# A change to a kernel

A Trainium2 kernel in raw Bass for eight cores. Each change is traced through the code before it is run; then its result is given, and at the end why.

## The inputs

From the reference program:

~~~python
D_MODEL = 2048
BATCH = 1
SEQ = 256
DEPTH = 1
CHUNK = 64
N_META = 16
MIX_DIM = D_MODEL
MLA_HEADS = 8
D_NOPE = 128
D_ROPE = 64
D_QK = D_NOPE + D_ROPE
D_V = 128
Q_RANK = 384
KV_RANK = 512
ROPE_THETA = 10000.0
ATTN_DIM = MLA_HEADS * D_V
Q_BLOCK = 128
CONV_DIM = MIX_DIM - ATTN_DIM
CONV_WIDTH = 3
IN_DIM = Q_RANK + KV_RANK + D_ROPE + 3 * CONV_DIM
PEER_HEADS = 8
N_KEYS = 128
N_EXPERTS = N_KEYS * N_KEYS
D_KEY = 256
D_HALF = D_KEY // 2
PEER_TOPK = 16
PEER_BLOCK = 128
DEEPNORM_ALPHA = (2.0 * DEPTH) ** 0.25
DEEPNORM_BETA = (8.0 * DEPTH) ** -0.25
EPS = 1e-5
NEG_INF = -1e30
kernel_name = "hybrid_mla_shortconv_peer_deepnorm"
_drawn_inputs = setup_inputs
def setup_inputs(seed: int = 0) -> dict:
    key = jax.random.key(seed)
    ks = jax.random.split(key, 24)
    f32 = jnp.float32
    def nrm(k, shape, scale):
        return jax.random.normal(k, shape, f32) * scale
    def gain(k, shape):
        return 1.0 + 0.02 * jax.random.normal(k, shape, f32)
    return {
        "x": nrm(ks[0], (BATCH, SEQ, D_MODEL), 1.0),
        "meta_tokens": nrm(ks[1], (N_META, D_MODEL), 1.0),
        "ln0_g": gain(ks[2], (D_MODEL,)),
        "ln0_b": nrm(ks[3], (D_MODEL,), 0.02),
        "w_in": nrm(ks[4], (DEPTH, D_MODEL, IN_DIM), D_MODEL ** -0.5),
        "q_norm_g": gain(ks[5], (DEPTH, Q_RANK)),
        "kv_norm_g": gain(ks[6], (DEPTH, KV_RANK)),
        "w_uq": nrm(ks[7], (DEPTH, Q_RANK, MLA_HEADS * D_QK), Q_RANK ** -0.5),
        "w_ukv": nrm(ks[8], (DEPTH, KV_RANK, MLA_HEADS * (D_NOPE + D_V)), KV_RANK ** -0.5),
        "conv_w": nrm(ks[9], (DEPTH, CONV_WIDTH, CONV_DIM), CONV_WIDTH ** -0.5),
        "attn_out_g": gain(ks[10], (DEPTH, ATTN_DIM)),
        "conv_out_g": gain(ks[11], (DEPTH, CONV_DIM)),
        "w_o": nrm(ks[12], (DEPTH, MIX_DIM, D_MODEL), MIX_DIM ** -0.5 * DEEPNORM_BETA),
        "ln1_g": gain(ks[13], (DEPTH, D_MODEL)),
        "ln1_b": nrm(ks[14], (DEPTH, D_MODEL), 0.02),
        "peer_w_query": nrm(ks[15], (DEPTH, D_MODEL, PEER_HEADS * D_KEY), D_MODEL ** -0.5),
        "peer_sub_keys": nrm(ks[16], (DEPTH, 2, N_KEYS, D_HALF), D_HALF ** -0.5),
        "peer_u": nrm(ks[17], (DEPTH, N_EXPERTS, D_MODEL), D_MODEL ** -0.5),
        "peer_v": nrm(ks[18], (DEPTH, N_EXPERTS, D_MODEL), DEEPNORM_BETA),
        "ln2_g": gain(ks[19], (DEPTH, D_MODEL)),
        "ln2_b": nrm(ks[20], (DEPTH, D_MODEL), 0.02),
    }
def setup_inputs(seed=0):
    import zlib
    import numpy as np
    out = dict(_drawn_inputs(seed))
    spreads = {}
    factors = {}
    for name, (base, spread) in spreads.items():
        noise = np.random.default_rng([zlib.crc32(name.encode()), seed]).standard_normal(out[name].shape)
        drawn = base * np.exp(spread * noise) if base else spread * noise
        out[name] = __import__('jax').numpy.asarray(drawn.astype(out[name].dtype))
    for name, factor in factors.items():
        out[name] = (out[name] * factor).astype(out[name].dtype)
    return out
~~~

## The kernel

This version passes the check below. Parts that the changes do not touch are left out, as marked.

~~~python
from contextlib import ExitStack
import numpy as np
import concourse.bass as bass
from concourse import mybir
ALU = mybir.AluOpType
ACT = mybir.ActivationFunctionType
AX = mybir.AxisListType
F32 = mybir.dt.float32
U32 = mybir.dt.uint32
I32 = mybir.dt.int32
P = 128
CORES = 8
D = 2048
KT = D // P
SEQ, META = 256, 16
L = META + SEQ
T = SEQ // CORES
J = P // T
W = D // J
PREV = 2
HEADS, D_NOPE, D_ROPE, D_V = 8, 128, 64, 128
HALF = D_ROPE // 2
D_QK = D_NOPE + D_ROPE
Q_RANK, KV_RANK = 384, 512
QT, KVT = Q_RANK // P, KV_RANK // P
HPG = HEADS // J
CONV_DIM = 1024
CT = CONV_DIM // P
CONV_W = 3
CHUNK = 64
OFF_KR = Q_RANK + KV_RANK
OFF_B = OFF_KR + D_ROPE
OFF_C = OFF_B + CONV_DIM
OFF_H = OFF_C + CONV_DIM
PEER_HEADS, N_KEYS, D_HALF, TOPK = 8, 128, 128, 16
BATCHES = PEER_HEADS // J
TILES = BATCHES * TOPK
ALPHA = 2.0 ** 0.25
EPS = 1e-5
SCALE = float(D_QK) ** -0.5
NEG = -2.0 ** 100
THETA = 10000.0
KEY_TILES = [(0, P), (P, P), (2 * P, META)]
KV_W = KV_RANK + D_ROPE + Q_RANK
RING = 15
PAIRS = RING // 2
BN = 6
QUARTER_W = W // 4
MOST_W = W - QUARTER_W
WARM_MATMULS = 6
class Columns:
    def __init__(self, *fields):
        self.at, self.width = {}, 0
        for name, n in fields:
            self.at[name] = (self.width, n)
            self.width += n
    def cut(self, array, name, parts=P):
        lo, n = self.at[name]
        return array[0:parts, lo:lo + n]
EARLY = Columns(("ident", P), ("same_token", P), ("block_mask", J), ("ln0_gT", KT), ("ln0_bT", KT),
                ("conv_w", CT * CONV_W), ("conv_g", CT))
ROWS = Columns(("ln0_g", W), ("ln0_b", W), ("kv_g", KV_RANK), ("q_g", Q_RANK), ("attn_g", HPG * D_V), ("mask", L),
               ("ln1_g", W), ("ln1_b", W), ("ln2_g", W), ("ln2_b", W))
MIDDLE = Columns(("key_cos", 3 * HALF), ("key_sin", 3 * HALF), ("q_cos", HALF), ("q_sin", HALF),
                 ("iota", TOPK), ("sub_keys", 2 * N_KEYS))
SPREADS = [(lo, min(512, ROWS.width - lo)) for lo in range(0, ROWS.width, 512)]
ROW_PARTS = J * len(SPREADS)
def order_of_tokens(core):
    own = META + core * T
    first = list(range(own - PREV, own + T))
    return first + [p for p in list(range(META, L)) + list(range(META)) if p not in first]
def constants(core):
    pos = np.array(order_of_tokens(core))
    p = np.arange(P)
    inv = (1.0 / (np.float32(THETA) ** (np.arange(0, D_ROPE, 2, dtype=np.float32) / D_ROPE))).astype(np.float32)
    def tables(positions):
        ang = positions.astype(np.float32)[:, None] * inv[None, :]
        return np.cos(ang), np.sin(ang)
    key_cos, key_sin = np.zeros((2, P, 3, HALF), np.float32)
    for t, (lo, n) in enumerate(KEY_TILES):
        key_cos[:n, t], key_sin[:n, t] = tables(pos[lo:lo + n])
    q_cos, q_sin = tables(META + core * T + p % T)
    chunk = np.where(pos < META, 0, (pos - META) // CHUNK + 1)
    mask = np.where(chunk <= core * T // CHUNK + 1, 0.0, NEG)
    return {
        "ident": np.eye(P), "same_token": p[:, None] % T == p[None, :] % T,
        "block_mask": p[:, None] // T == np.arange(J)[None, :],
        "mask": np.broadcast_to(mask, (J, L)), "key_cos": key_cos.reshape(P, -1), "key_sin": key_sin.reshape(P, -1),
        "q_cos": q_cos, "q_sin": q_sin, "iota": np.broadcast_to(np.arange(TOPK), (P, TOPK)),
    }
X_ORDER = (2, 0, 1)
STREAM = ([("x", t) for t in X_ORDER]
          + [item for i in range(KT // 2) for item in (("ch", 2 * i), ("ch", 2 * i + 1), ("kvq", i))]
          + [("uq", k) for k in range(QT)] + [("b", k) for k in range(KT // 2)] + [("uk", k) for k in range(2)]
          + [("uv", k) for k in range(2)] + [("wo", k) for k in range(KT)] + [("pq", k) for k in range(KT)])
N_LOADS = len(STREAM)
LATE = (TILES - 2, TILES - 1)
KEPT, FIRST_OWNER, LAST_OWNER, PERIOD = 12, 8, 27, 3
ENTRIES = tuple(range(FIRST_OWNER, TILES))
OWNERS = tuple(g for g in ENTRIES if g < KEPT or g <= LAST_OWNER and (g - KEPT) % PERIOD < PERIOD - 1)
N_ENTRIES, N_OWNERS = len(ENTRIES), len(OWNERS)
KEPT_OWNERS = KEPT - FIRST_OWNER
FIRST_BATCH = TOPK - FIRST_OWNER
OWNER_SETS = (slice(0, KEPT_OWNERS), slice(KEPT_OWNERS, N_OWNERS, 2), slice(KEPT_OWNERS + 1, N_OWNERS, 2))
N_GROUPS = -(-N_ENTRIES // 4)
UNSKIPPED_DOTS = 6
ID0 = 8192.0
PLACE = {item: n for n, item in enumerate(STREAM)}
def build(nc, x_all, early_in, rows_in, middle_in, weights, peer_uv, out):
    ctx = ExitStack()
    def sb(name, shape, dt=F32):
        return ctx.enter_context(nc.sbuf_tensor(name, shape, dt))
    def sem(name):
        return ctx.enter_context(nc.semaphore(name))
    with ctx:
        ring = sb("ring", [P, RING, D])
        early, middle = sb("early", [P, EARLY.width]), sb("middle", [P, MIDDLE.width])
        rows_sb = sb("rows_sb", [P, ROWS.width])
        hT = sb("hT", [P, KT * L])
        own_h = sb("own_h", [P, W])
        stats, own_stats = sb("stats", [P, 3, J * BN]), sb("own_stats", [P, 2 * BN])
        spread_stats = sb("spread_stats", [P, J * 2 * BN])
        mv = sb("mv", [P, 4, 2])
        std, rstd = sb("std", [P, 4]), sb("rstd", [P, 1])
        ln0_scale = sb("ln0_scale", [P, 3, 2])
        ones, eps = sb("ones", [P, P]), sb("eps", [P, 1])
        y, tap = sb("y", [P, CT, T]), sb("tap", [P, CT, T])
        square = sb("square", [P, KV_RANK])
        mean_sq = sb("mean_sq", [P, 8])
        rms = sb("rms", [P, 8])
        ckv = sb("ckv", [P, 3, KV_RANK])
        krot, rope_a = sb("krot", [P, 3, D_ROPE]), sb("rope_a", [P, D_ROPE])
        cqn, cqT = sb("cqn", [T, Q_RANK]), sb("cqT", [P, QT, T])
        ckvT, krT = sb("ckvT", [P, KVT * L]), sb("krT", [D_ROPE, L])
        qn, qrot, qrope_a = sb("qn", [P, HPG, D_NOPE]), sb("qrot", [P, HPG, D_ROPE]), sb("qrope_a", [P, HPG, D_ROPE])
        qnT, qrT = sb("qnT", [P, HPG, P]), sb("qrT", [D_ROPE, HPG, P])
        qp, qpT = sb("qp", [P, HPG * KV_RANK]), sb("qpT", [P, KVT * HPG * P])
        prob = sb("prob", [P, HPG * L])
        smx = sb("smx", [P, HPG, 4])
        pT, pTm = sb("pT", [P, 2 * HPG * P]), sb("pTm", [META, HPG * P])
        on, mixA = sb("on", [P, HPG, D_V]), sb("mixA", [P, HPG, P])
        bsb, oc, mixC = sb("bsb", [P, CONV_DIM // J]), sb("oc", [P, CT, T]), sb("mixC", [P, CT, T])
        conv_rms = sb("conv_rms", [P, T])
        tv, ti = sb("tv", [P, 2, TOPK]), sb("ti", [P, 2, TOPK], U32)
        tif = sb("tif", [P, 2, TOPK])
        best, bi = sb("best", [P, TOPK]), sb("bi", [P, TOPK], U32)
        bhl, bhlf = sb("bhl", [P, 2, TOPK], U32), sb("bhlf", [P, 2, TOPK])
        key = sb("key", [P, 2, TILES])
        row_f, rows, late_rows = sb("row_f", [P, TILES]), sb("rows", [P, TILES], U32), sb("late_rows", [P, 6], U32)
        gate, gsum = sb("gate", [P, TILES]), sb("gsum", [P, 4])
        dot, acted = sb("dot", [P, TILES, 2]), sb("acted", [P, TILES, 2])
        count_i, count = sb("count_i", [P, N_KEYS + TILES], I32), sb("count", [P, N_KEYS + TILES])
        id_sum, gate_sum, partner = sb("id_sum", [P, TILES]), sb("gate_sum", [P, TILES]), sb("partner", [P, TILES])
        lower, higher, paired = sb("lower", [P, TILES]), sb("higher", [P, TILES]), sb("paired", [P, TILES])
        skipped, keep, owned = sb("skipped", [P, TILES]), sb("keep", [P, TILES]), sb("owned", [P, TILES])
        partner_i, partner_token = sb("partner_i", [P, TILES], U32), sb("partner_token", [P, TILES])
        def reuse(buffer, *shapes):
            lo = 0
            for shape in shapes:
                n, names = int(np.prod(shape)), "abc"[:len(shape)]
                yield buffer[:, lo:lo + n].rearrange(f"p ({' '.join(names)}) -> p {' '.join(names)}",
                                                     **dict(zip(names, shape)))
                lo += n
            assert lo <= buffer.shape[1]
        resid, h1, h1_alpha, spread, mixing, sc, sc2, pqT, cand = reuse(
            hT, (W,), (W,), (W,), (J, P), (TILES, T), (2, N_KEYS), (2, N_KEYS), (2, P), (TOPK * TOPK,))
        hot, cand2, pq = reuse(ckvT, (2, TOPK, TOPK), (TOPK * TOPK,), (2 * D_HALF,))
        h1T, gate_rows = reuse(qpT, (J, P), (N_OWNERS, T))
        key_distance, = reuse(own_h, (4, N_KEYS))
        key2_places = ([prob[:, n * 2 * N_KEYS:(n + 1) * 2 * N_KEYS] for n in range(2)]
                       + [square[:, n * 2 * N_KEYS:(n + 1) * 2 * N_KEYS] for n in range(2)])
        table = tap[:, :, :].rearrange("p c t -> p (c t)")
        h1_rows = rows_sb[:, 0:D]
        key1T_places = ([ckv[:, t, :] for t in range(3)] + [qp[:, n * 512:(n + 1) * 512] for n in range(2)]
                        + [rows_sb[:, D:D + 512]])
        iota, mine = count[:, 0:N_KEYS], count[:, N_KEYS:N_KEYS + TILES]
        row_chunks, row_blocks = square[0:ROW_PARTS, :], ckv[0:ROW_PARTS, :, :].rearrange("p t n -> p (t n)")
        csb, = reuse(pT, (W,))
        usb, = reuse(prob, (W,))
        meta_part, q_part = reuse(qp, (KV_RANK,), (Q_RANK + D_ROPE,))
        avT, = reuse(qp, (KVT, HPG * P))
        qp, = reuse(qp, (HPG, KV_RANK))
        pT, = reuse(pT, (2, HPG * P))
        key1T_places += [pT[:, 0, :]]
        prob, = reuse(prob, (HPG, L))
        hT = hT[:, :].rearrange("p (k n) -> p k n", k=KT)
        ckvT = ckvT[:, :].rearrange("p (m n) -> p m n", m=KVT)
        qpT = qpT[:, :].rearrange("p (m n) -> p m n", m=KVT)
        psum = ctx.enter_context(nc.psum_tensor("psum", [P, 8 * 512], F32))
        ps = [psum[:, b * 512:(b + 1) * 512] for b in range(8)]
        partner_h1 = psum[:, 4 * 512:8 * 512]
        out_rows = psum[:, QUARTER_W:QUARTER_W + W]
        out_most, out_rest = out_rows[:, 0:MOST_W], out_rows[:, MOST_W:W]
        ident, same_token = EARLY.cut(early, "ident"), EARLY.cut(early, "same_token")
        landed = [sem(f"landed{s}") for s in range(RING)]
        gathered = [sem(f"gathered{s}") for s in range(PAIRS)]
        late_u_landed = [sem(f"late_u{g}_landed") for g in LATE]
        next_to_last_v_landed, last_v_landed = sem("next_to_last_v_landed"), [sem(f"last_v{h}_landed") for h in range(3)]
        early_loaded, rows_loaded, middle_loaded = sem("early_loaded"), sem("rows_loaded"), sem("middle_loaded")
        blocks_made, rows_spread, rows_copied = sem("blocks_made"), sem("rows_spread"), sem("rows_copied")
        used = {kind: sem(f"{kind}_used") for kind in ("ch", "kvq", "uq", "b", "uk", "uv", "wo", "pq", "u", "v")}
        vec_step = sem("vec_step")
        eps_set, var_ready, rooted = sem("eps_set"), sem("var_ready"), sem("rooted")
        ln0_scaled, x_normed_act, x_normed_dve = sem("ln0_scaled"), sem("x_normed_act"), sem("x_normed_dve")
        own_picked, own_ready = sem("own_picked"), sem("own_ready")
        stats_spread, stats_folded = sem("stats_spread"), sem("stats_folded")
        h_turned, hT_even, hT_odd = sem("h_turned"), sem("hT_even"), sem("hT_odd")
        c_copied, u_ready, u_turned, conv_done = sem("c_copied"), sem("u_ready"), sem("u_turned"), sem("conv_done")
        kv_done, q_parted, meta_parted = sem("kv_done"), sem("q_parted"), sem("meta_parted")
        folded, squared = sem("folded"), sem("squared")
        cq_ready, cq_turned, cqT_ready = sem("cq_ready"), sem("cq_turned"), sem("cqT_ready")
        ckv_ready, krot_ready, k_turned = sem("ckv_ready"), sem("krot_ready"), sem("k_turned")
        kT_act, kT_dve = sem("kT_act"), sem("kT_dve")
        qn_ready, qr_ready, q_turned, qnT_ready, qrT_ready = (sem("qn_ready"), sem("qr_ready"), sem("q_turned"),
                                                              sem("qnT_ready"), sem("qrT_ready"))
        qp_act, qp_dve, qp_turned = sem("qp_act"), sem("qp_dve"), sem("qp_turned")
        qpT_act, qpT_dve = sem("qpT_act"), sem("qpT_dve")
        scored, shifted, exped, p_ready = sem("scored"), sem("shifted"), sem("exped"), sem("p_ready")
        p_turned, pT_copied, pTm_copied = sem("p_turned"), sem("pT_copied"), sem("pTm_copied")
        av_done, av_act, av_dve = sem("av_done"), sem("av_act"), sem("av_dve")
        o_squared, o_summed, o_normed, o_turned, mixA_ready = (sem("o_squared"), sem("o_summed"), sem("o_normed"),
                                                               sem("o_turned"), sem("mixA_ready"))
        b_copied, b_turned, oc_squared, oc_summed, mixC_ready = (sem("b_copied"), sem("b_turned"), sem("oc_squared"),
                                                                 sem("oc_summed"), sem("mixC_ready"))
        spread_ready = sem("spread_ready")
        h1_ready, h1_turned, h1T_act, h1T_dve, h1_spread = (sem("h1_ready"), sem("h1_turned"), sem("h1T_act"),
                                                            sem("h1T_dve"), sem("h1_spread"))
        pq_copied, pq_turned, pqT_copied, keyed, sc_copied = (sem("pq_copied"), sem("pq_turned"), sem("pqT_copied"),
                                                              sem("keyed"), sem("sc_copied"))
        best_shifted, gate_exped, rows_ready, gated = (sem("best_shifted"), sem("gate_exped"), sem("rows_ready"),
                                                       sem("gated"))
        gelu_done, mixing_ready = sem("gelu_done"), sem("mixing_ready")
        most_done = sem("most_done")
        counted, count_ready, h1_copied = sem("counted"), sem("count_ready"), sem("h1_copied")
        keys_ready, key_distant, key2_made = sem("keys_ready"), sem("key_distant"), sem("key2_made")
        key1_made = {batch: sem(f"key1_made{batch}") for batch in range(BATCHES)}
        tabled, key1_turned, key1T_copied = sem("tabled"), sem("key1_turned"), sem("key1T_copied")
        table_copied, looked_up, lookup_read = sem("table_copied"), sem("looked_up"), sem("lookup_read")
        token_rows_ready, token_rows_turned = sem("token_rows_ready"), sem("token_rows_turned")
        token_rowsT_copied, mixing_joined = sem("token_rowsT_copied"), sem("mixing_joined")
        partner_h1_ready = sem("partner_h1_ready")
        out_ready, stored = sem("out_ready"), sem("stored")
        def pair(g):
            lo = 2 * (g % PAIRS)
            return ring[:, lo:lo + 2, :].rearrange("p s n -> p (s n)")
        def slot(kind, k, width=D):
            if kind in ("u", "v"):
                return pair(k)[:, 0:D] if kind == "u" else pair(k)[:, D:2 * D]
            return ring[:, PLACE[kind, k] % RING, 0:width]
        spare_slot = ring[:, RING - 1, :]
        token_rows = spare_slot[:, 0:N_OWNERS * P].rearrange("p (i n) -> p i n", i=N_OWNERS)
        def key1(n):
            at = (n - FIRST_BATCH) % TOPK
            return spare_slot[:, at * N_KEYS:(at + 1) * N_KEYS]
        def key1T(n):
            return key1T_places[n // 4][:, (n % 4) * P:(n % 4 + 1) * P]
        def token_rowsT(i):
            return key1T_places[i // 4][:, (i % 4) * P:(i % 4 + 1) * P]
        def wait_landed(eng, kind, k):
            n = PLACE[kind, k]
            eng.wait_ge(landed[n % RING], 16 * (n // RING + 1))
        def wait_gathered(eng, g):
            eng.wait_ge(gathered[g % PAIRS], 16 * (g // PAIRS + 1))
        def wait_slot_free(eng, n):
            if n >= RING:
                kind, k = STREAM[n - RING]
                if kind == "x":
                    eng.wait_ge(hT_odd, KT // 2)
                else:
                    eng.wait_ge(used[kind], k + 1)
        def wait_pair_free(eng, g):
            if g >= PAIRS:
                eng.wait_ge(used["v"], g - PAIRS + 1)
            else:
                latest = max(n for n in range(N_LOADS) if n % RING in (2 * g, 2 * g + 1))
                kind, k = STREAM[latest]
                eng.wait_ge(used[kind], k + 1)
        spread_banks = (0, 1, 2, 4, 5, 6, 7, 0, 1)
        assert len(spread_banks) == len(SPREADS)
        def ch_part(k, which, g):
            return slot("ch", k).rearrange("p (w g n) -> p w g n", w=2, g=2)[:, which, g]
        def kvq_part(k, lo, n):
            return slot("kvq", k // 2, 2 * KV_W).rearrange("p (k n) -> p k n", k=2)[:, k % 2, lo:lo + n]
# ... lines 284 to 301 left out
        def _(pool):
# ... lines 303 to 306 left out
            def number(tiles, first):
                lo, step, n = N_KEYS + tiles[0], tiles[1] - tiles[0], len(tiles)
                nc.gpsimd.iota(count_i[:, lo:lo + step * (n - 1) + 1:step], [[P, n]], base=int(ID0) + P * first,
                               channel_multiplier=1).then_inc(counted, 1)
            nc.gpsimd.iota(count_i[:, :], [[1, N_KEYS + TILES]], base=0, channel_multiplier=0).then_inc(counted, 1)
            pool.wait_ge(counted, 1)
            number(OWNERS[0:KEPT_OWNERS], 0)
            number(OWNERS[KEPT_OWNERS::2], KEPT_OWNERS)
            number(OWNERS[KEPT_OWNERS + 1::2], KEPT_OWNERS + len(OWNERS[KEPT_OWNERS::2]))
            between = tuple(range(KEPT + 2, LAST_OWNER + 2, PERIOD))
            beyond = tuple(g for g in range(LAST_OWNER + 1, TILES) if g not in between)
            number(between, N_OWNERS)
            number(beyond, N_OWNERS + len(between))
            pool.wait_ge(counted, 6)
            nc.gpsimd.tensor_copy(count[:, :], count_i[:, :]).then_inc(count_ready, 1)
            def gather(o, pieces, index, done):
                source = peer_uv.rearrange("e (h n) -> (e h) n", h=pieces) if pieces > 1 else peer_uv[:, :]
                pool.indirect_dma_start(o, None, source, bass.IndirectOffsetOnAxis(ap=index, axis=0),
                                        bounds_check=pieces * N_KEYS * N_KEYS - 1, oob_is_err=False).then_inc(done, 16)
            for g in range(LATE[0]):
                if g == 0:
                    pool.wait_ge(rows_ready, 1)
                elif g == KEPT:
                    pool.wait_ge(rows_ready, 2)
                wait_pair_free(pool, g)
# ... lines 332 to 341 left out
        def _(pe):
            mm = nc.tensor.matmul
            def rows_of(j, n=T):
                return slice(j * n, (j + 1) * n)
            def fold_stats(bank, count, width):
                pe.wait_ge(stats_spread, count)
                mm(ps[bank][:, 0:width], same_token, spread_stats[:, 0:width], start=True, stop=True
                   ).then_inc(stats_folded, 1)
            def spread_rows(n):
                lo, w = SPREADS[n]
                if spread_banks[n] in spread_banks[:n]:
                    pe.wait_ge(rows_copied, spread_banks.index(spread_banks[n]) + 1)
                mm(ps[spread_banks[n]][:, 0:w], row_blocks[:, n * P:(n + 1) * P], row_chunks[:, 0:w],
                   start=True, stop=True).then_inc(rows_spread, 1)
# ... lines 356 to 374 left out
            def conv_inputs(k):
                pe.wait_ge(hT_even if k % 2 == 0 else hT_odd, k // 2 + 1)
                wait_landed(pe, "ch", k)
                for which in range(2):
                    for g in range(2):
                        last = mm(ps[which][rows_of(g, 64), :], hT[:, k, 0:64], ch_part(k, which, g),
                                  start=k == 0, stop=k == KT - 1)
                last.then_inc(used["ch"], 1)
            def latent(k):
                wait_landed(pe, "kvq", k // 2)
                for t in range(2):
                    mm(ps[4 + t][:, :], hT[:, k, t * P:(t + 1) * P], kvq_part(k, 0, KV_RANK),
                       start=k == 0, stop=k == KT - 1)
                    last = mm(ps[2][:, t * D_ROPE:(t + 1) * D_ROPE], hT[:, k, t * P:(t + 1) * P],
                              kvq_part(k, KV_RANK, D_ROPE), start=k == 0 and t == 0, stop=k == KT - 1 and t == 1)
                if k == KT - 1:
                    last.then_inc(kv_done, 1)
            def latent_quarters(i):
                first, final = i == 0, i == KT // J - 1
                for what, bank, at, lo, n, tokens in (
                        ("ckv", 6, 0, 0, KV_RANK, slice(L - T, L)),
                        ("q", 7, 0, KV_RANK + D_ROPE, Q_RANK, slice(PREV, PREV + T)),
                        ("kr", 7, Q_RANK, KV_RANK, D_ROPE, slice(L - T, L))):
                    for j in range(J):
                        k = J * i + j
                        last = mm(ps[bank][rows_of(j), at:at + n], hT[:, k, tokens], kvq_part(k, lo, n),
                                  start=first and what != "kr", stop=final and what != "q")
                        if what == "kr" and j % 2 == 1:
                            last.then_inc(used["kvq"], 1)
# ... lines 404 to 414 left out
            def gate_b(i):
                wait_landed(pe, "b", i)
                if i == 0:
                    pe.wait_ge(c_copied, 1)
                w = slot("b", i).rearrange("p (k j n) -> p k j n", k=2, j=J)
                for kk in range(2):
                    k = 2 * i + kk
                    for j in range(J):
                        last = mm(ps[0][rows_of(j), 0:CONV_DIM // J], hT[:, k, PREV:PREV + T], w[:, kk, j],
                                  start=k == 0, stop=k == KT - 1)
                last.then_inc(used["b"], 1)
# ... lines 426 to 514 left out
            pe.wait_ge(pT_copied, 1)
            pe.wait_ge(pTm_copied, 1)
            for m in range(KVT):
                o = ps[6 + m // 2][:, (m % 2) * HPG * P:(m % 2 + 1) * HPG * P]
                for t, (lo, n) in enumerate(KEY_TILES):
                    last = mm(o, ckv[0:n, t, m * P:(m + 1) * P], pT[:, t, :] if t < 2 else pTm[:, :],
                              start=t == 0, stop=t == 2)
                if m % 2 == 1:
                    last.then_inc(av_done, 1)
            def project(n):
                wait_landed(pe, "wo", n)
                for j in range(J):
                    if n < CT:
                        stat = mixC[:, n, :]
                    else:
                        h = n - CT
                        stat = mixA[:, h % HPG, (h // HPG) * T:(h // HPG + 1) * T]
                    last = mm(ps[1][rows_of(j), :], stat, slot("wo", n)[:, j * W:(j + 1) * W],
                              start=False, stop=n == KT - 1)
                last.then_inc(used["wo"], 1)
            pe.wait_ge(av_act, 1)
            pe.wait_ge(av_dve, 1)
            for i in range(HPG):
                for m in range(KVT):
                    if i == 0 and m % 2 == 0:
                        wait_landed(pe, "uv", m // 2)
                    w = slot("uv", m // 2).rearrange("p (m h n) -> p m h n", m=2, h=HEADS)[:, m % 2]
                    for j in range(J):
                        last = mm(ps[2][rows_of(j), i * D_V:(i + 1) * D_V],
                                  avT[:, m, i * P + j * T:i * P + (j + 1) * T], w[:, HPG * j + i],
                                  start=m == 0, stop=m == KVT - 1)
                    if i == HPG - 1 and m % 2 == 1:
                        last.then_inc(used["uv"], 1)
            mm(ps[1][:, :], ident, own_h[:, :], start=True, stop=False)
            pe.wait_ge(mixC_ready, 1)
            project(0)
            project(1)
            pe.wait_ge(o_squared, 1)
            mm(ps[3][:, 0:1], same_token, mean_sq[:, 4:5], start=True, stop=True).then_inc(o_summed, 1)
            project(2)
            project(3)
            pe.wait_ge(o_normed, 1)
            for i in range(HPG):
                last = nc.tensor.transpose(ps[3][:, P + i * P:P + (i + 1) * P], on[:, i, :], ident)
            last.then_inc(o_turned, 1)
            for n in range(4, CT):
                project(n)
            pe.wait_ge(mixA_ready, 1)
            for n in range(CT, KT):
                project(n)
            fold_stats(3, 1, J * BN)
            pe.wait_ge(h1_ready, 1)
            for m in range(J):
                last = nc.tensor.transpose(ps[2 + m // 2][:, (m % 2) * P:(m % 2 + 1) * P], h1[:, m * P:(m + 1) * P],
                                           ident)
            last.then_inc(h1_turned, 1)
            def query(n):
                wait_landed(pe, "pq", n)
                batch, i = n // (KT // 2), n % (KT // 2)
                w = slot("pq", n).rearrange("p (k j n) -> p k j n", k=2, j=J)
                for kk in range(2):
                    k = 2 * i + kk
                    for j in range(J):
                        last = mm(ps[batch][rows_of(j), 0:2 * D_HALF], h1T[:, k % J, (k // J) * T:(k // J + 1) * T],
                                  w[:, kk, j], start=k == 0, stop=k == KT - 1)
                last.then_inc(used["pq"], 1)
            def turn_query(batch):
                pe.wait_ge(pq_copied, batch + 1)
                if batch:
                    pe.wait_ge(sc_copied, batch)
                for c in range(2):
                    last = nc.tensor.transpose(ps[3][:, c * P:(c + 1) * P], pq[:, c * D_HALF:(c + 1) * D_HALF], ident)
                last.then_inc(pq_turned, 1)
            def score_keys(batch):
                pe.wait_ge(pqT_copied, batch + 1)
                sub = MIDDLE.cut(middle, "sub_keys")
                for c in range(2):
                    last = mm(ps[3][:, (2 + c) * P:(3 + c) * P], pqT[:, c, :], sub[:, c * N_KEYS:(c + 1) * N_KEYS],
                              start=True, stop=True)
                last.then_inc(keyed, 1)
            pe.wait_ge(h1T_act, 1)
            pe.wait_ge(h1T_dve, 1)
            for n in range(KT // 2):
                query(n)
            turn_query(0)
            query(KT // 2)
            score_keys(0)
            pe.wait_ge(spread_ready, 1)
            for j in range(J):
                last = mm(ps[4 + j][:, :], spread[:, j, :], h1, start=True, stop=True)
            last.then_inc(h1_spread, 1)
            def add_to_table(n):
                batch = ENTRIES[n] // TOPK
                pe.wait_ge(key1_made[batch], n + 1 - batch * FIRST_BATCH)
                pe.wait_ge(key2_made, 2 * (n + 1))
                mm(ps[2][:, 0:2 * N_KEYS], key1(n), key2_places[n % 4], start=n == 0, stop=n == N_ENTRIES - 1
                   ).then_inc(tabled, 1)
                group = n // 4
                if n % 4 == 0 and group >= 4:
                    pe.wait_ge(key1T_copied, group - 3)
                nc.tensor.transpose(ps[4 + group % 4][:, (n % 4) * P:(n % 4 + 1) * P], key1(n), ident
                                    ).then_inc(key1_turned, 1)
            def look_up(n):
                pe.wait_ge(key1T_copied, n // 4 + 1)
                if n >= 2:
                    pe.wait_ge(lookup_read, n - 1)
                width = 2 * N_KEYS if ENTRIES[n] in OWNERS else N_KEYS
                mm(ps[2 + n % 2][:, 0:width], key1T(n), table[:, 0:width], start=True, stop=True
                   ).then_inc(looked_up, 1)
            for n in range(KT // 2 + 1, KT - 1):
                query(n)
            pe.wait_ge(h1_copied, J)
            for n in range(FIRST_BATCH // 2):
                add_to_table(n)
            query(KT - 1)
            turn_query(1)
            score_keys(1)
            for n in range(FIRST_BATCH // 2, N_ENTRIES):
                add_to_table(n)
            mm(out_most, ident, h1_alpha[:, 0:MOST_W], start=True, stop=False)
            mm(out_rest, ident, h1_alpha[:, MOST_W:W], start=True, stop=False)
            def v_part(g, j, lo, n):
                return slot("v", g).rearrange("p (q j n) -> p j q n", q=4, j=J)[:, j, lo:lo + n]
            def turn_token_rows():
                pe.wait_ge(token_rows_ready, len(OWNER_SETS))
                for i in range(N_OWNERS):
                    group = i // 4
                    if i % 4 == 0 and group >= 2:
                        pe.wait_ge(token_rowsT_copied, group - 1)
                    nc.tensor.transpose(ps[2 + group % 2][:, (i % 4) * P:(i % 4 + 1) * P], token_rows[:, i, :], ident
                                        ).then_inc(token_rows_turned, 1)
            def spread_partner_h1(i):
                if i:
                    pe.wait_ge(used["u"], OWNERS[i - 1] + 1)
                else:
                    pe.wait_ge(token_rowsT_copied, -(-N_OWNERS // 4))
                for j in range(J):
                    last = mm(ps[4 + j][:, :], token_rowsT(i)[rows_of(j), :], h1_rows[rows_of(j), j * 512:(j + 1) * 512],
                              start=True, stop=True)
                last.then_inc(partner_h1_ready, 1)
            for g in range(TILES - 1):
                if g == UNSKIPPED_DOTS - 1:
                    pe.wait_ge(table_copied, 1)
                    pe.wait_ge(sc_copied, 2)
                    look_up(0)
                    look_up(1)
                elif g == UNSKIPPED_DOTS:
                    for n in range(2, N_ENTRIES):
                        look_up(n)
                    turn_token_rows()
                elif g == OWNERS[0] - 1:
                    spread_partner_h1(0)
                if g in OWNERS:
                    i = OWNERS.index(g)
                    if i + 1 < N_OWNERS:
                        spread_partner_h1(i + 1)
                    pe.wait_ge(mixing_joined, i + 1)
                else:
                    pe.wait_ge(mixing_ready, g + 1)
                if g in LATE:
                    pe.wait_ge(next_to_last_v_landed, 16)
                else:
                    wait_gathered(pe, g)
                for j in range(J):
                    mm(out_most[rows_of(j), :], mixing[:, g, :], v_part(g, j, 0, 3), start=False, stop=False)
                for j in range(J):
                    last = mm(out_rest[rows_of(j), :], mixing[:, g, :], v_part(g, j, 3, 1), start=False, stop=False)
                last.then_inc(used["v"], 1)
                if g == LATE[0] - 1:
                    for n in range(WARM_MATMULS):
                        mm(ps[2][:, 0:W // 2], ident, h1_alpha[:, 0:W // 2], start=True, stop=True)
            g = TILES - 1
            pe.wait_ge(mixing_ready, g + 1)
            pe.wait_ge(last_v_landed[0], 16)
            for j in range(J):
                mm(out_most[rows_of(j), 0:W // 2], mixing[:, g, :], v_part(g, j, 0, 2), start=False, stop=False)
            pe.wait_ge(last_v_landed[1], 16)
            for j in range(J):
                last = mm(out_most[rows_of(j), W // 2:], mixing[:, g, :], v_part(g, j, 2, 1), start=False, stop=True)
            last.then_inc(most_done, 1)
            pe.wait_ge(last_v_landed[2], 16)
            for j in range(J):
                last = mm(out_rest[rows_of(j), :], mixing[:, g, :], v_part(g, j, 3, 1), start=False, stop=True)
            last.then_inc(used["v"], 1)
            fold_stats(3, 2, J * 2 * BN)
        @block.scalar
        def _(act):
            act.dma_start(early[:, :], early_in[:, :]).then_inc(early_loaded, 16)
            act.dma_start(row_chunks[:, :], rows_in[:, :]).then_inc(rows_loaded, 16)
            def copy_rows(n):
                lo, w = SPREADS[n]
                act.wait_ge(rows_spread, n + 1)
                nc.scalar.copy(rows_sb[:, lo:lo + w], ps[spread_banks[n]][:, 0:w]).then_inc(rows_copied, 1)
            def root(o, mean_square, scale=1.0):
                nc.scalar.activation(o, mean_square, ACT.Sqrt, scale=scale, bias=eps[0:o.shape[0], :]
                                     ).then_inc(rooted, 1)
            def deviation(norm, col, parts=P):
                act.wait_ge(var_ready, norm)
                root(std[0:parts, col:col + 1], mv[0:parts, col, 1:2])
            act.wait_ge(eps_set, 1)
            for n, (t, copies) in enumerate(zip(X_ORDER, (range(0, 5), range(5, 7), range(7, 9)))):
                deviation(n + 1, t, KEY_TILES[t][1])
                if t == 0:
                    act.wait_ge(ln0_scaled, 1)
                    nc.scalar.activation(slot("x", 0), slot("x", 0), ACT.Identity, scale=ln0_scale[:, 0, 0:1],
                                         bias=ln0_scale[:, 0, 1:2]).then_inc(x_normed_act, 1)
                for c in copies:
                    copy_rows(c)
            act.wait_ge(early_loaded, 16)
            g0, b0 = EARLY.cut(early, "ln0_gT"), EARLY.cut(early, "ln0_bT")
            for k in range(0, KT, 2):
                act.wait_ge(h_turned, k + 1)
                nc.scalar.activation(hT[:, k, :], ps[4 + k % 4][:, 0:L], ACT.Identity, scale=g0[:, k:k + 1],
                                     bias=b0[:, k:k + 1]).then_inc(hT_even, 1)
            def mean_square(src, dim, col, done, parts=P):
                nc.scalar.activation(square[0:parts, 0:src.shape[-1]], src, ACT.Square, scale=float(dim) ** -0.5,
                                     accum_out=mean_sq[0:parts, col:col + 1]).then_inc(done, 1)
            act.wait_ge(used["kvq"], KT // 2)
            nc.scalar.copy(q_part, ps[7][:, 0:Q_RANK + D_ROPE]).then_inc(q_parted, 1)
            nc.scalar.copy(csb, ps[0][:, :]).then_inc(c_copied, 1)
            act.wait_ge(folded, 1)
            for n, (src, dim, col, parts) in enumerate((
                    (ps[7][0:T, 0:Q_RANK], Q_RANK, 3, T), (ps[4], KV_RANK, 0, P), (ps[5], KV_RANK, 1, P),
                    (ps[6][0:META, :], KV_RANK, 2, META))):
                if col == 2:
                    act.wait_ge(folded, 3)
                mean_square(src, dim, col, squared, parts)
                act.wait_ge(squared, n + 1)
                root(rms[0:parts, col:col + 1], mean_sq[0:parts, col:col + 1])
            act.wait_ge(cq_turned, 1)
            nc.scalar.copy(cqT[:, :, :], ps[7][:, 0:QT * T].rearrange("p (k n) -> p k n", k=QT)).then_inc(cqT_ready, 1)
            act.wait_ge(used["uq"], QT)
            nc.scalar.copy(qn[:, :, :], ps[7][:, 0:HPG * D_QK].rearrange("p (i n) -> p i n", i=HPG)[:, :, 0:D_NOPE]
                           ).then_inc(qn_ready, 1)
            for m in (0, 2):
                act.wait_ge(k_turned, m + 1)
                nc.scalar.copy(ckvT[:, m, :], ps[2 + m][:, 0:L]).then_inc(kT_act, 1)
            act.wait_ge(q_turned, 1)
            nc.scalar.copy(qnT[:, :, :], ps[6][:, 0:HPG * P].rearrange("p (i n) -> p i n", i=HPG)
                           ).then_inc(qnT_ready, 1)
            act.wait_ge(used["b"], KT // 2)
            nc.scalar.copy(bsb[:, :], ps[0][:, 0:CONV_DIM // J]).then_inc(b_copied, 1)
            act.wait_ge(used["uk"], 2)
            nc.scalar.copy(qp[:, 0, :], ps[6][:, :]).then_inc(qp_act, 1)
            act.wait_ge(qp_turned, 1)
            nc.scalar.copy(qpT[:, :, 0:P], ps[6][:, :].rearrange("p (m n) -> p m n", m=KVT)).then_inc(qpT_act, 1)
            for i in range(HPG):
                act.wait_ge(shifted, i + 1)
                nc.scalar.activation(prob[:, i, :], prob[:, i, :], ACT.Exp, bias=smx[:, i, 1:2], scale=SCALE,
                                     accum_out=smx[:, i, 2:3]).then_inc(exped, 1)
            act.wait_ge(p_turned, 1)
            nc.scalar.copy(pT[:, :, :], ps[4][:, :].rearrange("p (t n) -> p t n", t=2)).then_inc(pT_copied, 1)
            act.wait_ge(oc_summed, 1)
            root(conv_rms[:, :], ps[0][:, 2 * P:2 * P + T], 1.0 / CONV_DIM)
            act.wait_ge(av_done, 1)
            nc.scalar.copy(avT[:, 0:2, :], ps[6][:, :].rearrange("p (m n) -> p m n", m=2)).then_inc(av_act, 1)
            act.wait_ge(used["uv"], 2)
            mean_square(ps[2][:, 0:HPG * D_V], HEADS * D_V, 4, o_squared)
            act.wait_ge(o_summed, 1)
            root(rms[:, 4:5], ps[3][:, 0:1])
            deviation(4, 3)
            act.wait_ge(h1_turned, 1)
            nc.scalar.copy(h1T[:, 0:2, :], ps[2][:, 0:2 * P].rearrange("p (m n) -> p m n", m=2)).then_inc(h1T_act, 1)
            def queries(batch):
                act.wait_ge(used["pq"], (batch + 1) * KT // 2)
                if batch:
                    act.wait_ge(pq_turned, batch)
                nc.scalar.copy(pq[:, :], ps[batch][:, 0:2 * D_HALF]).then_inc(pq_copied, 1)
                act.wait_ge(pq_turned, batch + 1)
                if batch:
                    act.wait_ge(keyed, batch)
                nc.scalar.copy(pqT, ps[3][:, 0:2 * P].rearrange("p (c n) -> p c n", c=2)
                               ).then_inc(pqT_copied, 1)
            def softmax_gate(batch):
                act.wait_ge(best_shifted, batch + 1)
                nc.scalar.activation(gate[:, batch * TOPK:(batch + 1) * TOPK], best[:, :], ACT.Exp, bias=gsum[:, 0:1], scale=1.0,
                                     accum_out=gsum[:, 1:2]).then_inc(gate_exped, 1)
            queries(0)
            act.wait_ge(h1_spread, 1)
            for j in range(J):
                nc.scalar.copy(h1_rows[:, j * 512:(j + 1) * 512], ps[4 + j][:, :]).then_inc(h1_copied, 1)
            softmax_gate(0)
            queries(1)
            softmax_gate(1)
            def copy_key1T(group):
                n = min(4, N_ENTRIES - 4 * group)
                act.wait_ge(key1_turned, 4 * group + n)
                nc.scalar.copy(key1T_places[group][:, 0:n * P], ps[4 + group % 4][:, 0:n * P]).then_inc(key1T_copied, 1)
            for group in range(FIRST_BATCH // 4):
                copy_key1T(group)
            act.wait_ge(keys_ready, 2)
            act.wait_ge(count_ready, 1)
            for n in range(FIRST_BATCH, N_ENTRIES):
                g, i = ENTRIES[n], n - FIRST_BATCH
                if n >= TOPK:
                    act.wait_ge(key1_turned, n - TOPK + 1)
                nc.scalar.activation(key_distance[:, i % 2, :], iota, ACT.Abs, scale=-1.0, bias=key[:, 0, g:g + 1]
                                     ).then_inc(key_distant, 1)
                act.wait_ge(key_distant, i + 1)
                nc.scalar.activation(key1(n), key_distance[:, i % 2, :], ACT.Relu, scale=-1.0, bias=ones[:, 0:1]
                                     ).then_inc(key1_made[1], 1)
# ... lines 816 to 819 left out
            for g in range(TILES):
# ... lines 821 to 826 left out
                act.wait_ge(used["u"], g + 1)
                n = 2 if g in OWNERS else 1
                nc.scalar.activation(acted[:, g, 0:n], dot[:, g, 0:n], ACT.Gelu).then_inc(gelu_done, 1)
                act.wait_ge(gelu_done, g + 1)
# ... lines 831 to 838 left out
        def _(dve):
            steps = [0]
            def step(ins):
                steps[0] += 1
                ins.then_inc(vec_step, 1)
            def settle():
                dve.wait_ge(vec_step, steps[0])
            def link(ins):
                step(ins)
                settle()
            roots = [0]
            def rooted_next():
                roots[0] += 1
                dve.wait_ge(rooted, roots[0])
            def spread_own(width):
                mask = EARLY.cut(early, "block_mask")
                shape = [P, J, width]
                nc.vector.tensor_tensor(spread_stats[:, 0:J * width].rearrange("p (j s) -> p j s", j=J),
                                        own_stats[:, 0:width].unsqueeze(1).to_broadcast(shape),
                                        mask.unsqueeze(2).to_broadcast(shape), ALU.mult).then_inc(stats_spread, 1)
            def block_norm(o, src, g, b, bank, count, done, width, pieces=1):
                dve.wait_ge(stats_folded, count)
                nc.vector.bn_aggr(mv[:, 3, :], ps[bank][:, 0:J * width]).then_inc(var_ready, 1)
                dve.wait_ge(var_ready, 3 + count)
                cuts = [slice(n * W // pieces, (n + 1) * W // pieces) for n in range(pieces)]
                step(nc.vector.scalar_tensor_tensor(out=resid, in0=src, scalar=mv[:, 3, 0:1], in1=g,
                                                    op0=ALU.subtract, op1=ALU.mult))
                rooted_next()
                link(nc.vector.reciprocal(rstd[:, :], std[:, 3:4]))
                for cut in cuts:
                    nc.vector.scalar_tensor_tensor(out=o[:, cut], in0=resid[:, cut], scalar=rstd[:, 0:1], in1=b[:, cut],
                                                   op0=ALU.mult, op1=ALU.add).then_inc(done, 1)
            def row_stats(t):
                n = KEY_TILES[t][1]
                wait_landed(dve, "x", t)
                for c in range(J):
                    step(nc.vector.bn_stats(stats[0:n, t, c * BN:(c + 1) * BN],
                                            slot("x", t)[0:n, c * 512:(c + 1) * 512]))
                settle()
                nc.vector.bn_aggr(mv[0:n, t, :], stats[0:n, t, :]).then_inc(var_ready, 1)
            def row_scale(t):
                n = KEY_TILES[t][1]
                rooted_next()
                link(nc.vector.reciprocal(ln0_scale[0:n, t, 0:1], std[0:n, t:t + 1]))
                if t == 0:
                    nc.vector.tensor_scalar(ln0_scale[:, t, 1:2], mv[:, t, 0:1], ln0_scale[:, t, 0:1], -1.0,
                                            ALU.mult, ALU.mult).then_inc(ln0_scaled, 1)
                else:
                    nc.vector.tensor_scalar(slot("x", t)[0:n], slot("x", t)[0:n], mv[0:n, t, 0:1],
                                            ln0_scale[0:n, t, 0:1], ALU.subtract, ALU.mult).then_inc(x_normed_dve, 1)
# ... lines 889 to 923 left out
            def rotate(o, other, src, cos, sin, done):
                lo, hi = slice(0, HALF), slice(HALF, D_ROPE)
                for half, other_half in ((lo, hi), (hi, lo)):
                    step(nc.vector.tensor_tensor(o[..., half], src[..., half], cos, ALU.mult))
                    step(nc.vector.tensor_tensor(other[..., half], src[..., other_half], sin, ALU.mult))
                settle()
                nc.vector.tensor_tensor(o[..., lo], o[..., lo], other[..., lo], ALU.subtract).then_inc(done, 1)
                nc.vector.tensor_tensor(o[..., hi], o[..., hi], other[..., hi], ALU.add).then_inc(done, 1)
            def rotate_keys(t, raw):
                n = KEY_TILES[t][1]
                if t:
                    dve.wait_ge(krot_ready, 2 * t)
                cos, sin = (MIDDLE.cut(middle, name, n)[:, t * HALF:(t + 1) * HALF] for name in ("key_cos", "key_sin"))
                rotate(krot[0:n, t, :], rope_a[0:n, :], raw, cos, sin, krot_ready)
            def rms_norm(o, src, col, gain, done, parts=P):
                rooted_next()
                link(nc.vector.reciprocal(rms[0:parts, col:col + 1], rms[0:parts, col:col + 1]))
                nc.vector.scalar_tensor_tensor(out=o, in0=src, scalar=rms[0:parts, col:col + 1], in1=gain,
                                               op0=ALU.mult, op1=ALU.mult).then_inc(done, 1)
# ... lines 943 to 1021 left out
            def top16(values, indices, src, spare):
                link(nc.vector.max(values[:, 0:8], src))
                step(nc.vector.max_index(indices[:, 0:8], values[:, 0:8], src))
                link(nc.vector.match_replace(spare, values[:, 0:8], src, -3.0e38))
                link(nc.vector.max(values[:, 8:16], spare))
                step(nc.vector.max_index(indices[:, 8:16], values[:, 8:16], spare))
            def pick(batch):
# ... lines 1029 to 1062 left out
                if batch == 0:
                    nc.vector.tensor_copy(rows[:, 0:KEPT], row_f[:, 0:KEPT]).then_inc(rows_ready, 1)
                dve.wait_ge(gate_exped, batch + 1)
                link(nc.vector.reciprocal(gsum[:, 2:3], gsum[:, 1:2]))
# ... lines 1067 to 1071 left out
            def make_key2(n):
                g = ENTRIES[n]
                if n >= 4:
                    dve.wait_ge(tabled, n - 3)
                for c, weight in enumerate((mine, gate)):
                    nc.vector.tensor_scalar(key2_places[n % 4][:, c * N_KEYS:(c + 1) * N_KEYS], iota, key[:, 1, g:g + 1],
                                            weight[:, g:g + 1], ALU.is_equal, ALU.mult).then_inc(key2_made, 1)
# ... lines 1079 to 1088 left out
            def weigh(g):
                if g in LATE:
                    dve.wait_ge(late_u_landed[g - LATE[0]], 16)
                else:
                    wait_gathered(dve, g)
                owner = g in OWNERS
                ins = nc.vector.scalar_tensor_tensor(
                    out=spare_slot if owner else slot("u", g), in0=slot("u", g),
                    scalar=1.0 if g < KEPT else keep[:, g:g + 1], in1=h1_rows, op0=ALU.mult, op1=ALU.mult,
                    accum_out=dot[:, g, 0:1])
                if not owner:
# ... lines 1100 to 1102 left out
            def weigh_for_partner(g):
                dve.wait_ge(partner_h1_ready, OWNERS.index(g) + 1)
                settle()
                nc.vector.scalar_tensor_tensor(
                    out=slot("u", g), in0=slot("u", g), scalar=1.0, in1=partner_h1, op0=ALU.mult, op1=ALU.mult,
                    accum_out=dot[:, g, 1:2]).then_inc(used["u"], 1)
# ... lines 1109 to 1112 left out
            for n, g in enumerate(ENTRIES):
                dve.wait_ge(looked_up, n + 1)
                sums = ((id_sum, 0), (gate_sum, N_KEYS)) if g in OWNERS else ((id_sum, 0),)
                for total, lo in sums:
                    ins = nc.vector.scalar_tensor_tensor(out=key_distance[:, 2 * (n % 2) + lo // N_KEYS, :], in0=iota,
# ... lines 1118 to 1141 left out
            link(tt(skipped[:, :], skipped[:, :], paired[:, :], ALU.mult))
            link(stt(out=row_f[:, KEPT:], in0=skipped[:, KEPT:], scalar=float(N_KEYS * N_KEYS), in1=row_f[:, KEPT:],
                     op0=ALU.mult, op1=ALU.add))
            step(ts(late_rows[:, 0:2], row_f[:, LATE[0]:TILES], 2.0, None, ALU.mult))
# ... lines 1146 to 1149 left out
            settle()
            nc.vector.tensor_copy(rows[:, KEPT:], row_f[:, KEPT:]).then_inc(rows_ready, 1)
            step(ts(keep[:, :], skipped[:, :], -1.0, 1.0, ALU.mult, ALU.add))
            step(tt(owned[:, :], owned[:, :], paired[:, :], ALU.mult))
# ... lines 1154 to 1157 left out
            def at_tiles(array, c):
                tiles = OWNERS[OWNER_SETS[c]]
                return array[:, tiles[0]:tiles[-1] + 1:tiles[1] - tiles[0]]
            for c, owner_set in enumerate(OWNER_SETS):
                grid = [P, len(OWNERS[owner_set]), J, T]
                tt(token_rows[:, owner_set, :].rearrange("p m (j t) -> p m j t", j=J),
                   iota[:, 1:T + 1].unsqueeze(1).unsqueeze(1).to_broadcast(grid),
# ... lines 1165 to 1169 left out
            for c, owner_set in enumerate(OWNER_SETS):
                grid = [P, len(OWNERS[owner_set]), T]
                step(tt(gate_rows[:, owner_set, :], token_rows[:, owner_set, 0:T],
                        at_tiles(gate_sum, c).unsqueeze(2).to_broadcast(grid), ALU.mult))
            for g in range(UNSKIPPED_DOTS, TILES):
                if g == OWNERS[0]:
                    dve.wait_ge(token_rows_turned, N_OWNERS)
                    settle()
                weigh(g)
                if g - 1 in OWNERS:
                    dve.wait_ge(mixing_ready, g)
                    stt(out=mixing[:, g - 1, :], in0=gate_rows[:, OWNERS.index(g - 1), :],
                        scalar=acted[:, g - 1, 1:2], in1=mixing[:, g - 1, :], op0=ALU.mult, op1=ALU.add
                        ).then_inc(mixing_joined, 1)
                if g in OWNERS:
                    weigh_for_partner(g)
            dve.wait_ge(most_done, 1)
# ... lines 1187 to 1192 left out
def kernel(**inputs):
# ... lines 1194 to 1197 left out
    def joined(table, names, parts):
        return np.ascontiguousarray(np.concatenate([np.asarray(table[n], np.float32).reshape(parts, -1)
                                                    for n in names], axis=1))
    def everywhere(v):
        return np.broadcast_to(v, (J, v.size))
    def row_chunks(rows):
        padded = np.zeros((J, len(SPREADS), 512), np.float32)
        for c, (lo, w) in enumerate(SPREADS):
            padded[:, c, 0:w] = rows[:, lo:lo + w]
        return np.ascontiguousarray(padded.transpose(1, 0, 2).reshape(ROW_PARTS, 512))
    def k_pairs(w):
        return w.reshape(KT // 2, 2, P, -1).transpose(0, 2, 1, 3).reshape(KT // 2, P, -1)
# ... lines 1210 to 1240 left out
    ap = {n: nc.dram_tensor(f"in_{n}", v.shape, F32, kind="ExternalInput").ap() for n, v in maps[0].items()}
    out = nc.dram_tensor("out", (P, W), F32, kind="ExternalOutput").ap()
# ... lines 1243 to 1249 left out
~~~

## The check

Each version is built for the chip and then run in the instruction-level simulator with its race detector on. The run must end, and the outputs must be finite and agree with the reference within bounds. A version can fail by a data race, a semaphore race, a deadlock, NaN or inf, wrong values, a read of memory that it has not written, or a refusal by the build. The simulator fills memory that was never written with NaN and refuses most reads of bytes that still belong to an earlier tile.

## Change 1, to the kernel above

~~~diff
--- before.py
+++ after.py
@@ -95,7 +95,7 @@
           + [("uv", k) for k in range(2)] + [("wo", k) for k in range(KT)] + [("pq", k) for k in range(KT)])
 N_LOADS = len(STREAM)
 LATE = (TILES - 2, TILES - 1)
-KEPT, FIRST_OWNER, LAST_OWNER, PERIOD = 12, 8, 27, 3
+KEPT, FIRST_OWNER, LAST_OWNER, PERIOD = 12, 6, 25, 3
 ENTRIES = tuple(range(FIRST_OWNER, TILES))
 OWNERS = tuple(g for g in ENTRIES if g < KEPT or g <= LAST_OWNER and (g - KEPT) % PERIOD < PERIOD - 1)
 N_ENTRIES, N_OWNERS = len(ENTRIES), len(OWNERS)
@@ -662,7 +662,6 @@
                     for n in range(2, N_ENTRIES):
                         look_up(n)
                     turn_token_rows()
-                elif g == OWNERS[0] - 1:
                     spread_partner_h1(0)
                 if g in OWNERS:
                     i = OWNERS.index(g)
~~~

### Trace

1. The diff, in order.
   - Hunk 1: `FIRST_OWNER` goes 8 to 6 and `LAST_OWNER` 27 to 25. This alters `ENTRIES`, `OWNERS`, `FIRST_BATCH`, `OWNER_SETS`, `N_GROUPS`, and through them `token_rows`, `gate_rows`, `key1`, `key1T_places` and the wait counts.
   - Hunk 2: PE drops `elif g == OWNERS[0] - 1:`, so `spread_partner_h1(0)` (banks 4-7) runs in the `g == UNSKIPPED_DOTS` branch.

2. Numbers. J = 4, TILES = 32, PAIRS = 7. ENTRIES is 6..31, 26 entries (was 24). OWNERS is 6..11, then 12, 13, 15, 16, 18, 19, 21, 22, 24, 25: 16 (was 15). KEPT_OWNERS = 6, FIRST_BATCH = 10, N_GROUPS = 7.

3. Do the buffers still hold these? `token_rows` needs 16*128 = 2048 columns, exactly D. `gate_rows` follows (J,P) in `qpT`: 512 + 16*32 = 1024, and `qpT` has 4*2*128 = 1024. The 26 turned keys need seven places: three in `ckv`, two in `qp`, one in `rows_sb`, then `pT[:, 0, :]`. Group 6 holds n = 24, 25, which is 256 columns, the width of that last place. `pT` was last read by the value products, finished before `av_done`, on which ACT waited long before. All fit exactly.

4. Does `number` cover every tile? The sets are 6..11; 12,15,18,21,24; 13,16,19,22,25; `between` = range(14,27,3) = 14,17,20,23,26; `beyond` = 27..31. Firsts are 0, 6, 11, 16, 21, and 6+5+5+5+5 = 26. All strides are uniform. The largest id is 8192 + 25*128 + 127 = 11519, below 2*ID0. `OWNER_SETS` lengths 6, 5, 5 match the `at_tiles` slices.

5. Does `key1` reuse a column too early? n = 0..9 use places 6..15; n = 10..25 use 0..15. At n = 16, place 6 was n = 0's, and ACT waits `key1_turned` >= 1. The table product precedes that transpose on PE, and the Trainium skill's tensor-engine page says MATMULs complete in program order, so both reads are over. At n = 25 the wait is 10, for n = 9.

6. Can table building lock up? PE runs n = 0..4 before `query(KT - 1)`. `make_key2(9)` waits `tabled` >= 6, which comes after `score_keys(1)`. Until there PE needs `sc_copied` 1 and ACT's `queries(1)`, both preceding a second pick, so the printed dependencies advance. n = 16, 20, 24 wait `key1T_copied` 1, 2, 3. ACT copies groups 0 and 1 (10//4 = 2) first, then its key loop needs at most `key1_turned` 10. Group 2 needs 12 turned, reached without its own copy. The remaining group copies lie in a left-out range.

7. Hunk 2. With OWNERS[0] = 6 the old test would be g == 5, shadowed by `g == UNSKIPPED_DOTS - 1`; the moved call therefore still executes. At g = 6 PE runs look-ups 2..25, `turn_token_rows()`, then waits `token_rowsT_copied` >= 4. It spreads owner 0, then `spread_partner_h1(1)` waits `used["u"]` >= 7, and PE waits `mixing_joined` >= 1.

8. Is there a circle at g = 6? DVE at its first trip waits `token_rows_turned` 16, weighs 6, then waits `partner_h1_ready` 1, which PE gives before waiting on `used["u"]`. `weigh_for_partner(6)` raises `used["u"]` to 7. DVE at g = 7 needs `gathered` for pair 0, which needs `used["v"]` >= 1, already given by g = 0. Then `mixing_ready` 7 lets the join signal PE. A middle trip: i = 7 (g = 13) spreads i = 8 after `used["u"]` 14. The last owner, 25, joins at g = 26. No circle appears on PE and DVE.

9. ACT's `token_rowsT` copies lie in left-out lines before `act.wait_ge(used["u"], g + 1)`. They must come after gelu 5 and before the wait for 7; their exact trip is not printed. Trip 6 suits both versions, while 5 or 7 would lock. This remains a residual risk, not a finding.

10. Do banks or slots clash? Token transposes use banks 2 and 3, after `token_rows_ready` 3, hence after the look-up reads. Spreads in 4-7 follow ACT's key copies and then each `used["u"]`. `weigh` overwrites `spare_slot` only after 16 transposes and `settle()`, which covers the `gate_rows` reads. Overwriting key places by `token_rowsT` follows every look-up.

11. Weighing: no printed line fails. The riskiest access is `spare_slot` at g = 6, closed by `dve.wait_ge(token_rows_turned, N_OWNERS)` and the settle; the main uncertainty is the hidden ACT copy trip. A pass is forecast.

Verdict before the run: it passes the check (chance of passing: 77 in 100).

### Result

The version passed the check. It also gave the right result on a Trainium2 chip.

## Why change 1 passed

A near version deadlocked:

~~~text
DeadlockException: Deadlock detected!
simulate(): machine quiescent with 33 timeline(s) still parked — deadlock:
  core 0 I-1416: parked on SemWait { wait: SyncWait { sync_type: semaphore, id: 142, ant_name: Some("u_used"), wait_mode: sem_ge_imm, wait_value: Some(7), wait_reg: None }, receive_overhead_ns: 29 }
  core 0 I-187: parked on SemWait { wait: SyncWait { sync_type: semaphore, id: 242, ant_name: Some("out_ready"), wait_mode: sem_ge_imm, wait_value: Some(1), wait_reg: None }, receive_overhead_ns: 0 }
[cut]
~~~

From that version to this one:

~~~diff
--- before.py
+++ after.py
@@ -663,5 +663,4 @@
                         look_up(n)
                     turn_token_rows()
-                elif g == OWNERS[0] - 1:
                     spread_partner_h1(0)
                 if g in OWNERS:
~~~

The weak place is the first spread of partner rows. With `FIRST_OWNER` at 6, `OWNERS[0] - 1` is 5, which equals `UNSKIPPED_DOTS - 1`. In one if/elif chain the earlier arm takes g == 5, so an arm testing `OWNERS[0] - 1` can no longer run. In the kernel before the change the first owner was 8, so the arm ran at g == 7.

The near version kept that arm. `spread_partner_h1(0)` was then not issued. At g == 6 PE called `spread_partner_h1(1)`, which runs `pe.wait_ge(used["u"], OWNERS[i - 1] + 1)`, a wait for 7. That count comes from `weigh_for_partner(6)`, which first needs `partner_h1_ready` at 1, and that increment belongs to the missing call. The message fits: a timeline parked on `u_used` for 7. The line names only I-1416, and ACT's `act.wait_ge(used["u"], g + 1)` at trip 6 asks for the same count, so the line does not settle the engine; either wait hangs on the missing call. The parked `out_ready` wait follows downstream.

Dropping the `elif` puts `spread_partner_h1(0)` under `elif g == UNSKIPPED_DOTS:`, straight after `turn_token_rows()` and ahead of `spread_partner_h1(1)` on the same queue. The matmuls that raise `partner_h1_ready` to 1 are then issued before PE waits for `used["u"]`, so the increment no longer depends on that wait. The rule, that only the first true arm of an if/elif chain runs, comes from the code; the message shows its effect.

The trace in hindsight. The forecast was right. Step 7 decided it: it saw the old test shadowed at g == 5 and the moved call still executing; step 8 then found no wait circle between PE and DVE. Two details were false without changing the verdict. Step 3 rested the reuse of `pT` on ACT's `av_done` wait, but the printed wait is for 1, which covers only m = 0 and 1 of the value products; it is ACT's later `act.wait_ge(used["uv"], 2)`, raised by PE after all of those products, that makes `pT` free. Step 1 listed `key1T_places` as altered, but that list is fixed; only the number of its places in use grows, from six to seven. The recount agrees: 26 entries, 16 owners, 2048 columns for `token_rows`, 1024 for `gate_rows` with its neighbour, a last group of 256 columns, ids up to 11519, waits of 1 and 10 on `key1_turned`. Step 9 rested on left-out ACT lines: its trip for the `token_rowsT` copies was a guess. The pass settles that those copies do not lock; the exact trip stays unprinted. Step 6 also leaned on left-out pick lines and group copies, and the pass settles that no lock arises there. The chip result was correct as well.

To carry over. When a constant that sets a loop trip moves, evaluate every if/elif test built on it and check that two arms do not land on the same trip. An arm shadowed this way drops its semaphore increment, and the waits behind it can then deadlock.
